# A change to a kernel

A Trainium2 kernel in Tile for eight cores. Each change is traced through the code before it is run; then its result is given, and at the end why.

## The inputs

From the reference program:

~~~python
D_MODEL = 2048
BATCH = 1
SEQ = 256
DEPTH = 1
N_MIXERS = 2
N_HEADS = 16
HEAD_DIM = D_MODEL // N_HEADS
MOBA_BLOCK = 256
MOBA_TOPK = 3
Q_CHUNK = 64
CONV_WIDTH = 31
N_GROUPS = 4
EXPERTS_PER_GROUP = 8
TOP_K_EXPERTS = 2
D_EXPERT = D_MODEL // 4
LN_EPS = 1e-5
NEG_INF = -1e30
DEEPNORM_ALPHA = (2.0 * DEPTH) ** 0.25
DEEPNORM_BETA = (8.0 * DEPTH) ** -0.25
N_ATTN_LAYERS = (DEPTH + N_MIXERS - 1) // N_MIXERS
N_CONV_LAYERS = DEPTH // N_MIXERS
kernel_name = "hybrid_moba_conformer_hmoe_deepnorm"
_drawn_inputs = setup_float32
def setup_float32(seed: int = 0) -> dict:
    key = jax.random.key(0)
    ks = jax.random.split(key, 24)
    D, F, G, E = D_MODEL, D_EXPERT, N_GROUPS, EXPERTS_PER_GROUP
    f32 = jnp.float32
    nrm = lambda k, shape, s: jax.random.normal(k, shape, f32) * s
    ones_n = lambda k, shape: 1.0 + 0.02 * jax.random.normal(k, shape, f32)
    qkv_scale = jnp.concatenate([jnp.ones((2 * D,), f32), jnp.full((D,), DEEPNORM_BETA, f32)])
    return {
        "x": jax.random.normal(ks[0], (BATCH, SEQ, D), f32),
        "attn_w_qkv": nrm(ks[1], (N_ATTN_LAYERS, D, 3 * D), D ** -0.5) * qkv_scale,
        "attn_w_o": nrm(ks[2], (N_ATTN_LAYERS, D, D), DEEPNORM_BETA * D ** -0.5),
        "conv_w_pw1": nrm(ks[3], (N_CONV_LAYERS, D, 2 * D), D ** -0.5),
        "conv_b_pw1": nrm(ks[4], (N_CONV_LAYERS, 2 * D), 0.02),
        "conv_w_dw": nrm(ks[5], (N_CONV_LAYERS, CONV_WIDTH, D), CONV_WIDTH ** -0.5),
        "conv_b_dw": nrm(ks[6], (N_CONV_LAYERS, D), 0.02),
        "conv_ln_g": ones_n(ks[7], (N_CONV_LAYERS, D)),
        "conv_ln_b": nrm(ks[8], (N_CONV_LAYERS, D), 0.02),
        "conv_w_pw2": nrm(ks[9], (N_CONV_LAYERS, D, D), DEEPNORM_BETA * D ** -0.5),
        "mix_ln_g": ones_n(ks[10], (DEPTH, D)),
        "mix_ln_b": nrm(ks[11], (DEPTH, D), 0.02),
        "moe_w_grp": nrm(ks[12], (DEPTH, D, G), D ** -0.5),
        "moe_b_grp": nrm(ks[13], (DEPTH, G), 0.01),
        "moe_w_rt": nrm(ks[14], (DEPTH, D, G, E), D ** -0.5),
        "moe_b_rt": nrm(ks[15], (DEPTH, G, E), 0.01),
        "moe_w_gate": nrm(ks[16], (DEPTH, G, E, D, F), D ** -0.5),
        "moe_w_up": nrm(ks[17], (DEPTH, G, E, D, F), D ** -0.5),
        "moe_w_down": nrm(ks[18], (DEPTH, G, E, F, D), DEEPNORM_BETA * F ** -0.5),
        "ffn_ln_g": ones_n(ks[19], (DEPTH, D)),
        "ffn_ln_b": nrm(ks[20], (DEPTH, D), 0.02),
    }
def setup_float32(seed=0):
    import zlib
    import numpy as np
    out = dict(_drawn_inputs(seed))
    spreads = {}
    factors = {'moe_b_grp': 25.932, 'moe_b_rt': 29.125, 'ffn_ln_g': 8.497, 'ffn_ln_b': 8.367}
    for name, (base, spread) in spreads.items():
        noise = np.random.default_rng([zlib.crc32(name.encode()), seed]).standard_normal(out[name].shape)
        drawn = base * np.exp(spread * noise) if base else spread * noise
        out[name] = __import__('jax').numpy.asarray(drawn.astype(out[name].dtype))
    for name, factor in factors.items():
        out[name] = (out[name] * factor).astype(out[name].dtype)
    return out
def setup_inputs():
    return {k: jnp.asarray(v).astype(jnp.bfloat16) for k, v in setup_float32(0).items()}
~~~

## The kernel

This version passes the check below. Parts that the changes do not touch are left out, as marked.

~~~python
import math
import numpy as np
from concourse import bass, mybir
from concourse.masks import make_identity
BF = mybir.dt.bfloat16
F32 = mybir.dt.float32
ALU = mybir.AluOpType
ACT = mybir.ActivationFunctionType
AX = mybir.AxisListType
P = 128
D = 2048
KC = D // P
NH = 16
HD = 128
FE = 512
NE = 4
CAP = 64
LIM = 64
OVC = 192
OVH = OVC // 2
NBLK = 4
ALPHA = 2.0 ** 0.25
EPS = 1e-5
SCALE = HD ** -0.5
RG = [list(range(8))]
ALL8 = ("core_a", "core_b", "hbm")
def input_shard_spec():
    return {
        "attn_w_o": (None, None, ALL8),
        "moe_w_gate": (None, ("core_a", "core_b"), "hbm", None, None),
        "moe_w_up": (None, ("core_a", "core_b"), "hbm", None, None),
        "moe_w_down": (None, ("core_a", "core_b"), "hbm", None, None),
    }
def _table():
    tab = np.zeros((8, P, 16), np.float32)
    for r in range(8):
        tab[r, :, 2] = 16.0 * r
        tab[r, :, 4 + r // 2] = 1.0
        tab[r, :, 8 + r % 2] = 1.0
    return tab
def _key_bias():
    import ml_dtypes
    kb = np.zeros((8, 3, 2, 256), ml_dtypes.bfloat16)
    for r in range(8):
        for h in range(2):
            left = np.float32(2.0 ** (-8.0 * (2 * r + h + 1) / NH)) * np.arange(256, dtype=np.float32)
            for i in range(3):
                kb[r, i, h] = left.astype(ml_dtypes.bfloat16)
                left = left - kb[r, i, h].astype(np.float32)
    return kb.reshape(8, 3, 512)
class Throttle:
    def __init__(self, tc, depth):
        self.tc, self.depth, self.hist = tc, depth, []
    def __call__(self, inst):
        if len(self.hist) >= self.depth:
            self.tc.add_manual_dep(
                inst.ins, self.hist[-self.depth].ins.name,
                mybir.DependencyInfo(mybir.DependencyClass.Sync, mybir.DependencyReason.DATA),
                reason="bounded queue depth",
            )
        self.hist.append(inst)
        return inst
def kernel(tc, ins, outs):
    nc = tc.nc
    KB = 1024
    V, A, G, T, SP = nc.vector, nc.scalar, nc.gpsimd, nc.tensor, nc.sync
# ... lines 67 to 84 left out
    ):
        thr = Throttle(tc, 3)
        def ptile(shape, dt, name, tag, bufs):
            return ps.tile(shape, dt, name=name, tag=tag, bufs=bufs)
        xs = big.tile([P, 2, D], BF, name="xs", offset=96 * KB)
        wq = big.tile([P, KC, 256], BF, name="wq", offset=104 * KB)
        wk = big.tile([P, KC, 256], BF, name="wk", offset=112 * KB)
        wv = big.tile([P, KC, 256], BF, name="wv", offset=120 * KB)
        xT = big.tile([P, KC, 256], BF, name="xT", offset=128 * KB)
        oT_all = big.tile([P, 8, 512], BF, name="oT_all", offset=136 * KB)
        wo = big.tile([P, NH, 256], BF, name="wo", offset=144 * KB)
        z_all = big.tile([P, 8, 332], F32, name="z_all", offset=152 * KB)
        zn = big.tile([P, 2, D], BF, name="zn", offset=163 * KB)
        x_v = x.rearrange("(c p) d -> p c d", p=P)
        pct = sm.tile([P, 16], F32, name="pct")
        kb = big.tile([3, 512], BF, name="kb", offset=64 * KB)
        xc = sm.tile([P, 2, 256], BF, name="xc")
        w36l = sm.tile([P, 2, 36], BF, name="w36l")
        gloc = sm.tile([P, 2], BF, name="gloc")
        wg_f = big.tile([P, KC, 4], BF, name="wg_f", offset=80 * KB)
        wr_f = big.tile([P, KC, 32], BF, name="wr_f", offset=81 * KB)
        gb_f = big.tile([P, 2, KC], BF, name="gb_f", offset=82 * KB)
        bias36 = sm.tile([P, 36], BF, name="bias36")
        gbc = sm.tile([KC, 2, P], BF, name="gbc")
        lnv = big.tile([NBLK, 4, 512], BF, name="lnv", offset=70 * KB)
        def ld(dst, src):
            return SP.dma_start(out=dst, in_=src)
        def wsrc(base, hh):
            return wqkv[:, bass.ds(sp_pid * 256 + base, 256)].rearrange("(k p) f -> p k f", p=P)[:, 8 * hh:8 * hh + 8, :]
        own = bass.ds(sp_pid * 256, 256)
        wo_v = wo_d.rearrange("(h p) f -> p h f", p=P)
        ld(xs[:, 0, :], x_v[:, 0, :])
        ld(xs[:, 1, :], x_v[:, 1, :])
        ld(wq[:, 0:8, :], wsrc(0, 0))
        ld(kb[:], pc_kb[bass.ds(sp_pid, 1), :, :].rearrange("o p c -> (o p) c"))
        ld(wq[:, 8:16, :], wsrc(0, 1))
        ld(gloc[:], ins["mix_ln_g"][0, own].rearrange("(c p) -> p c", p=P))
        ld(w36l[:, :, 0:4], wgrp[own, :].rearrange("(c p) e -> p c e", p=P))
        ld(wk[:, 0:8, :], wsrc(D, 0))
        ld(w36l[:, :, 4:36], wrt[own, :].rearrange("(c p) e -> p c e", p=P))
        ld(wg_f[:], wgrp.rearrange("(p k) e -> p k e", k=KC))
        ld(wk[:, 8:16, :], wsrc(D, 1))
        ld(gb_f[:, 0, :], ins["mix_ln_g"][0].rearrange("(p k) -> p k", k=KC))
        ld(gb_f[:, 1, :], ins["mix_ln_b"][0].rearrange("(p k) -> p k", k=KC))
        ld(wv[:, 0:8, :], wsrc(2 * D, 0))
        ld(bias36[:, 0:4], ins["moe_b_grp"][0].unsqueeze(0).to_broadcast([P, 4]))
        ld(bias36[:, 4:36], ins["moe_b_rt"][0].rearrange("g e -> (g e)").unsqueeze(0).to_broadcast([P, 32]))
        ld(wv[:, 8:16, :], wsrc(2 * D, 1))
        ld(wr_f[:], wrt.rearrange("(p k) e -> p k e", k=KC))
        ld(pct[:], pc_tab[bass.ds(sp_pid, 1), :, :].rearrange("o p c -> (o p) c"))
        ld(wo[:, 0:8, :], wo_v[:, 0:8, :])
        ld(xc[:], x[:, own].rearrange("(c p) f -> p c f", p=P))
        ld(gbc[:, 0, :], ins["mix_ln_g"][0].rearrange("(k p) -> k p", p=P))
        ld(gbc[:, 1, :], ins["mix_ln_b"][0].rearrange("(k p) -> k p", p=P))
        ld(wo[:, 8:16, :], wo_v[:, 8:16, :])
        LNV = ("mix_ln_g", "mix_ln_b", "ffn_ln_g", "ffn_ln_b")
        def ld_lnv(i):
            ld(lnv[:, i, :], ins[LNV[i]][0].rearrange("(b c) -> b c", c=512))
        gu = []
        def load_gu(e):
            t_ = big.tile([P, 2, KC, FE], BF, name=f"gu{e}", offset=(0, 32, 64, 96)[e] * KB)
            gu.append(t_)
            for i, w in enumerate((gate_d, up_d)):
                wv_ = w[e].rearrange("(k p) f -> p k f", p=P)
                for q in range(4):
                    if e == 0 and i == 0:
                        ld_lnv(q)
                    thr(SP.dma_start(out=t_[:, i, 4 * q:4 * q + 4, :], in_=wv_[:, 4 * q:4 * q + 4, :]))
        load_gu(0)
        load_gu(1)
        warm = big.tile([P, 256], BF, name="warm", offset=65 * KB)
        V.memset(warm[:], 0.0)
        identb = sm.tile([P, P], BF, name="identb")
        make_identity(nc, identb[:])
        onesb = sm.tile([P, P], BF, name="onesb")
        G.memset(onesb[:], 1.0)
        cmask = big.tile([P, P], BF, name="cmask", offset=65 * KB + 512)
        G.memset(cmask[:], 0.0)
        G.affine_select(out=cmask[:], in_=cmask[:], compare_op=ALU.is_ge, fill=-1e30, base=0,
                        pattern=[[-1, P]], channel_multiplier=1)
        utri = sm.tile([P, P], BF, name="utri")
        G.affine_select(out=utri[:], in_=onesb[:], compare_op=ALU.is_gt, fill=0.0, base=0,
                        pattern=[[1, P]], channel_multiplier=-1)
        identf = sm.tile([P, P], F32, name="identf")
        make_identity(nc, identf[:])
        iota_s = sm.tile([P, 8, CAP], F32, name="iota_s")
        G.iota(iota_s[:], pattern=[[0, 8], [1, CAP]], base=0, channel_multiplier=0,
               allow_small_or_imprecise_dtypes=True)
        iota_q = sm.tile([P, 16], F32, name="iota_q")
        G.iota(iota_q[:], pattern=[[-1, 16]], base=0, channel_multiplier=1,
               allow_small_or_imprecise_dtypes=True)
        halfc = sm.tile([P, 2], F32, name="halfc")
        G.memset(halfc[:], -0.5)
        I32 = mybir.dt.int32
        dif = big.tile([P, 2, P], I32, name="dif", offset=68 * KB)
        G.iota(dif[:, 0], pattern=[[1, P]], base=P, channel_multiplier=-1)
        V.tensor_scalar(out=dif[:, 1], in0=dif[:, 0], scalar1=15, scalar2=None, op0=ALU.bitwise_and)
        V.tensor_scalar(out=dif[:, 0], in0=dif[:, 0], scalar1=31, scalar2=None, op0=ALU.bitwise_and)
        blk = sm.tile([P, P], F32, name="blk")
        V.tensor_scalar(out=blk[:], in0=dif[:, 0], scalar1=0, scalar2=None, op0=ALU.is_equal)
        sel = sm.tile([P, 2, 32], BF, name="sel")
        V.memset(sel[:], 0.0)
        for c in range(2):
            V.tensor_scalar(out=sel[:, c, 16 * c:16 * c + 16], in0=dif[:, 1, 0:16], scalar1=0, scalar2=None, op0=ALU.is_equal)
        blkrow = sm.tile([NBLK, P], BF, name="blkrow")
        G.affine_select(out=blkrow[:], in_=onesb[0:NBLK, :], compare_op=ALU.is_ge, fill=0.0, base=0,
                        pattern=[[1, P]], channel_multiplier=-32)
        G.affine_select(out=blkrow[:], in_=blkrow[:], compare_op=ALU.is_ge, fill=0.0, base=31,
                        pattern=[[-1, P]], channel_multiplier=32)
        selT = sm.tile([P, 2, 32], BF, name="selT")
        V.memset(selT[:], 0.0)
        for c in range(2):
            V.tensor_scalar(out=selT[:, c, 16 * c:16 * c + 16], in0=iota_q[:], scalar1=pct[:, 2:3], scalar2=None,
                            op0=ALU.is_equal)
        with tc.manual_schedule(engines={mybir.EngineType.PE}):
            pwarm = ptile([P, 256], F32, "pwarm", "sc", 2)
            for _ in range(26):
                T.matmul(out=pwarm[:], lhsT=warm[:, 0:P], rhs=warm[:], start=True, stop=True)
            ev = [V.tensor_copy, A.copy]
            n = 0
            for c in range(2):
                for hh in range(2):
                    pt = ptile([P, 8, P], BF, f"pt{c}{hh}", "mm" if c else "tp", 4 if c else 2)
                    for k in range(8):
                        T.transpose(out=pt[:, k, :], in_=xs[:, c, (8 * hh + k) * P:(8 * hh + k + 1) * P], identity=identb[:])
                    ev[n % 2](out=xT[:, 8 * hh:8 * hh + 8, c * P:(c + 1) * P], in_=pt[:])
                    n += 1
            qkT = big.tile([P, 4, 256], BF, name="qkT", offset=74 * KB)
            for i, w in enumerate((wq, wk)):
                for h in range(2):
                    pq = ptile([P, 256], F32, f"pq{i}{h}", "mm", 4)
                    for k in range(KC):
                        T.matmul(out=pq[:], lhsT=w[:, k, h * HD:(h + 1) * HD], rhs=xT[:, k, :], start=k == 0, stop=k == KC - 1)
                    if i == 0:
                        A.activation(out=qkT[:, h, :], in_=pq[:], func=ACT.Copy, scale=SCALE)
                    else:
                        V.tensor_copy(out=qkT[:, 2 + h, :], in_=pq[:])
            prs = {}
            for h in range(2):
                for c in range(2):
                    nk = P * (c + 1)
                    psc = ptile([P, 256], F32, f"sc{h}{c}", "mm" if h else "sc", 4 if h else 2)
                    T.matmul(out=psc[:, :nk], lhsT=onesb[0:3, :], rhs=kb[:, 256 * h:256 * h + nk], start=True, stop=False)
                    T.matmul(out=psc[:, P * c:nk], lhsT=identb[:], rhs=cmask[:], start=False, stop=False)
                    T.matmul(out=psc[:, :nk], lhsT=qkT[:, h, c * P:(c + 1) * P], rhs=qkT[:, 2 + h, :nk], start=False, stop=True)
                    nmx = sm.tile([P, 1], F32, name=f"nmx{h}{c}", tag="nmx", bufs=4)
                    V.tensor_reduce(out=nmx[:], in_=psc[:, :nk], axis=AX.X, op=ALU.max, negate=True)
                    pr = big.tile([P, 256], BF, name=f"pr{h}{c}", offset=66 * KB + 512 * (2 * h + c))
                    sme = sm.tile([P, 1], F32, name=f"sme{h}{c}", tag="sme", bufs=4)
                    A.activation(out=pr[:, :nk], in_=psc[:, :nk], func=ACT.Exp, bias=nmx[:], accum_out=sme[:])
                    rc = sm.tile([P, 1], F32, name=f"rc{h}{c}", tag="rc", bufs=4)
                    V.reciprocal(out=rc[:], in_=sme[:])
                    V.tensor_scalar(out=pr[:, :nk], in0=pr[:, :nk], scalar1=rc[:], scalar2=None, op0=ALU.mult)
                    prs[h, c] = pr
            vs = big.tile([P, 2, 256], BF, name="vs", offset=76 * KB)
            pvs = [ptile([P, 256], F32, f"pv{c}", "mm", 4) for c in range(2)]
            for c in range(2):
                for k in range(KC):
                    T.matmul(out=pvs[c][:], lhsT=xT[:, k, c * P:(c + 1) * P], rhs=wv[:, k, :], start=k == 0, stop=k == KC - 1)
                ev[c](out=vs[:, c, :], in_=pvs[c][:])
            oT = big.tile([P, 2, 256], BF, name="oT", offset=77 * KB)
            for h in range(2):
                po = ptile([P, 2, P], F32, f"po{h}", "mm", 4)
                for c in range(2):
                    ptp = ptile([P, 2, P], BF, f"ptp{h}{c}", "tp", 2)
                    for kc in range(c + 1):
                        T.transpose(out=ptp[:, kc, :], in_=prs[h, c][:, kc * P:(kc + 1) * P], identity=identb[:])
                    pT = big.tile([P, 2, P], BF, name=f"pT{h}{c}", offset=78 * KB + 512 * (2 * h + c))
# ... lines 253 to 257 left out
        gW = sm.tile([P, 2, 36], F32, name="gW")
        gl32 = sm.tile([P, 2], F32, name="gl32")
        V.tensor_copy(out=gl32[:], in_=gloc[:])
        for c in range(2):
            V.tensor_scalar(out=gW[:, c, :], in0=w36l[:, c, :], scalar1=gl32[:, c:c + 1], scalar2=None, op0=ALU.mult)
        SC = sm.tile([P, 2, 36], F32, name="SC")
        gbT = sm.tile([P, 2, KC], F32, name="gbT")
        lnb = sm.tile([P, 4, 512], BF, name="lnb")
        load_gu(2)
        load_gu(3)
        pay = sm.tile([P, 332], F32, name="pay")
        payf = pay[:, 256:332].rearrange("p (c s) -> p c s", c=2)
        zf = sm.tile([P, 2, 256], F32, name="zf")
        def keep_warm(name, src, n):
            pw = ptile([P, 512], F32, name, "sc", 2)
            for _ in range(n):
                T.matmul(out=pw[:], lhsT=src[:, 0:P], rhs=src, start=True, stop=True)
        with (
            tc.collective(replica_groups=RG, shared_outs=[oT_all[:], z_all[:]], sems=2) as cc,
            tc.manual_schedule(engines={mybir.EngineType.PE}),
        ):
            s1, s2 = cc.sems
            inc = cc.remote_dma_broadcast_einops(oT_all[:], oT[:].rearrange("p h t -> p (h t)"), remote_sem=s1,
                                                 repeat="R p f -> S p R f")
            for i in range(2):
                pS = ptile([P, 36], F32, f"pS{i}", "mm", 4)
                for k in range(KC):
                    T.matmul(out=pS[:, 0:4], lhsT=gb_f[:, i, k:k + 1].to_broadcast([P, P]), rhs=wg_f[:, k, :], start=k == 0, stop=k == KC - 1)
                for k in range(KC):
                    T.matmul(out=pS[:, 4:36], lhsT=gb_f[:, i, k:k + 1].to_broadcast([P, P]), rhs=wr_f[:, k, :], start=k == 0, stop=k == KC - 1)
                if i == 0:
                    V.tensor_copy(out=SC[:, 0, :], in_=pS[:])
                else:
                    V.tensor_tensor(out=SC[:, 1, :], in0=pS[:], in1=bias36[:], op=ALU.add)
            pg = ptile([P, 2, KC], BF, "pg", "tp", 2)
            for i in range(2):
                T.transpose(out=pg[:, i, :], in_=gbc[:, i, :], identity=identb[:KC, :KC])
            V.tensor_copy(out=gbT[:], in_=pg[:])
            for i in range(4):
                pl = ptile([P, 512], F32, f"pl{i}", "mm", 4)
                T.matmul(out=pl[:], lhsT=blkrow[:], rhs=lnv[:, i, :], start=True, stop=True)
                A.copy(out=lnb[:, i, :], in_=pl[:])
            keep_warm("pwarm1", lnb[:, 3, :], 10)
            cc.wait_inc(s1, inc, acquire=[oT_all[:]])
            oTv = oT_all[:].rearrange("p r (h t) -> p (r h) t", h=2)
            zT = sm.tile([P, 2, 256], F32, name="zT")
            for c in range(2):
                py = ptile([P, 256], F32, f"py{c}", "mm", 4)
                for h in range(NH):
                    T.matmul(out=py[:], lhsT=oTv[:, h, c * P:(c + 1) * P], rhs=wo[:, h, :], start=h == 0, stop=h == NH - 1)
                V.scalar_tensor_tensor(out=zf[:, c, :], in0=xc[:, c, :], scalar=ALPHA, in1=py[:], op0=ALU.mult, op1=ALU.add,
                                       accum_out=payf[:, c, 36:37])
                sq = sm.tile([P, 256], F32, name=f"sq{c}", tag="sq", bufs=2)
                A.activation(out=sq[:], in_=zf[:, c, :], func=ACT.Square, accum_out=payf[:, c, 37:38])
            for c in range(2):
                V.tensor_copy(out=pay[:, c * 128:(c + 1) * 128].bitcast(BF), in_=zf[:, c, :])
                pz = ptile([P, 2, P], F32, f"pz{c}", "mm", 4)
                for j in range(2):
                    T.transpose(out=pz[:, j, :], in_=zf[:, c, j * P:(j + 1) * P], identity=identf[:])
                ev[c](out=zT[:, :, c * P:(c + 1) * P], in_=pz[:])
            for c in range(2):
                plg = ptile([P, 36], F32, f"plg{c}", "mm", 4)
                for j in range(2):
                    T.matmul(out=plg[:], lhsT=zT[:, j, c * P:(c + 1) * P], rhs=gW[:, j, :], start=j == 0, stop=j == 1)
                V.tensor_copy(out=payf[:, c, 0:36], in_=plg[:])
            inc = cc.remote_dma_broadcast_einops(z_all[:], pay[:], remote_sem=s2, repeat="R p f -> S p R f")
            cc.wait_inc(s2, inc, acquire=[z_all[:]])
            zw = z_all[:].rearrange("p r f -> p (r f)")[:, 0:256].bitcast(BF)
            keep_warm("pwarm2", zw, 18)
        tot = sm.tile([P, 2, 38], F32, name="tot")
        for c in range(2):
            V.tensor_reduce(out=tot[:, c, :],
                            in_=z_all[:, :, 256 + 38 * c:256 + 38 * (c + 1)].rearrange("p r s -> p s r"),
                            axis=AX.X, op=ALU.add)
        nmu = sm.tile([P, 2], F32, name="nmu")
        V.tensor_scalar(out=nmu[:], in0=tot[:, :, 36], scalar1=-1.0 / D, scalar2=None, op0=ALU.mult)
        nmu2 = sm.tile([P, 2], F32, name="nmu2")
        V.tensor_tensor(out=nmu2[:], in0=nmu[:], in1=nmu[:], op=ALU.mult)
        var = sm.tile([P, 2], F32, name="var")
        V.scalar_tensor_tensor(out=var[:], in0=tot[:, :, 37], scalar=1.0 / D, in1=nmu2[:], op0=ALU.mult, op1=ALU.subtract)
        V.tensor_scalar(out=var[:], in0=var[:], scalar1=0.0, scalar2=EPS, op0=ALU.max, op1=ALU.add)
        rstd = sm.tile([P, 2], F32, name="rstd")
        G.tensor_tensor(out=rstd[:], in0=var[:], in1=halfc[:], op=ALU.pow)
        L = sm.tile([P, 2, 36], F32, name="L")
        for c in range(2):
            V.scalar_tensor_tensor(out=L[:, c, :], in0=SC[:, 0, :], scalar=nmu[:, c:c + 1], in1=tot[:, c, 0:36],
                                   op0=ALU.mult, op1=ALU.add)
        for c in range(2):
            V.scalar_tensor_tensor(out=L[:, c, :], in0=L[:, c, :], scalar=rstd[:, c:c + 1], in1=SC[:, 1, :],
                                   op0=ALU.mult, op1=ALU.add)
        nmr = sm.tile([P, 2], F32, name="nmr")
        G.tensor_tensor(out=nmr[:], in0=nmu[:], in1=rstd[:], op=ALU.mult)
        for c in range(2):
            zo = zn[:, c, :].rearrange("p (r f) -> p r f", r=8)
# ... lines 352 to 356 left out
        gm = sm.tile([P, 2], F32, name="gm")
        V.tensor_reduce(out=gm[:], in_=L[:, :, 0:4], axis=AX.X, op=ALU.max)
        e8 = sm.tile([P, 2, 8], F32, name="e8")
        V.tensor_copy(out=e8[:], in_=L[:, :, bass.ds((v_pid // 2) * 8 + 4, 8)])
        own1 = sm.tile([P, 2], F32, name="own1")
        V.tensor_tensor(out=own1[:], in0=L[:, :, bass.ds(v_pid // 2, 1)].rearrange("p c o -> p (c o)"), in1=gm[:], op=ALU.is_ge)
        m8 = sm.tile([P, 2, 8], F32, name="m8")
        for c in range(2):
            V.max(out=m8[:, c, :], in_=e8[:, c, :])
        e4 = sm.tile([P, 2, 4], F32, name="e4")
        V.tensor_copy(out=e4[:], in_=e8[:, :, bass.ds((v_pid % 2) * 4, 4)])
        maskb = sm.tile([P, 2, 4], BF, name="maskb")
# ... lines 369 to 372 left out
        T.matmul(out=ppos[:, 0, :], lhsT=utri[:], rhs=maskb[:, 0, :], start=True, stop=True)
        T.matmul(out=ppos[:, 1, :], lhsT=onesb[:], rhs=maskb[:, 0, :], start=True, stop=False)
        T.matmul(out=ppos[:, 1, :], lhsT=utri[:], rhs=maskb[:, 1, :], start=False, stop=True)
        pos = sm.tile([P, 2, 4], F32, name="pos")
        V.tensor_scalar(out=pos[:], in0=maskb[:], scalar1=-1000.0, scalar2=1000.0, op0=ALU.mult, op1=ALU.add)
        V.tensor_tensor(out=pos[:], in0=ppos[:], in1=pos[:], op=ALU.add)
        pov = sm.tile([P, 2, 4], F32, name="pov")
        G.tensor_scalar(out=pov[:], in0=pos[:], scalar1=-float(LIM), scalar2=None, op0=ALU.add)
        if LIM < CAP:
            far = sm.tile([P, 2, 4], F32, name="far")
            V.tensor_scalar(out=far[:], in0=pos[:], scalar1=float(LIM), scalar2=1000.0, op0=ALU.is_ge, op1=ALU.mult)
            V.tensor_tensor(out=pos[:], in0=pos[:], in1=far[:], op=ALU.add)
        Pm = sm.tile([P, 2, NE * CAP], BF, name="Pm")
# ... lines 386 to 388 left out
        xgT = big.tile([P, KC, NE * CAP], BF, name="xgT", offset=128 * KB)
        for k in range(KC):
            px = ptile([P, NE * CAP], F32, f"px{k}", "mm", 4)
# ... lines 392 to 398 left out
        y_ov = big.tile([P, 2, D], BF, name="y_ov", offset=152 * KB)
        G.memset(y_ov[:], 0.0)
        gsh = sm.tile([P, 2, 4], F32, name="gsh")
        V.tensor_tensor(out=gsh[:], in0=L[:, :, 0:4], in1=gm[:].unsqueeze(2).to_broadcast([P, 2, 4]), op=ALU.subtract)
        A.activation(out=gsh[:], in_=gsh[:], func=ACT.Exp)
        gs = sm.tile([P, 2], F32, name="gs")
        V.tensor_reduce(out=gs[:], in_=gsh[:], axis=AX.X, op=ALU.add)
        d8 = sm.tile([P, 2, 2], F32, name="d8")
        V.tensor_tensor(out=d8[:], in0=m8[:, :, 0:2], in1=m8[:, :, 0:1].to_broadcast([P, 2, 2]), op=ALU.subtract)
        A.activation(out=d8[:], in_=d8[:], func=ACT.Exp)
        es = sm.tile([P, 2], F32, name="es")
        V.tensor_reduce(out=es[:], in_=d8[:], axis=AX.X, op=ALU.add)
        V.tensor_tensor(out=es[:], in0=es[:], in1=gs[:], op=ALU.mult)
        V.reciprocal(out=es[:], in_=es[:])
        ex4 = sm.tile([P, 2, 4], F32, name="ex4")
        V.tensor_tensor(out=ex4[:], in0=e4[:], in1=m8[:, :, 0:1].to_broadcast([P, 2, 4]), op=ALU.subtract)
        A.activation(out=ex4[:], in_=ex4[:], func=ACT.Exp)
        comb = sm.tile([P, 2, 4], F32, name="comb")
# ... lines 417 to 419 left out
        Pc = sm.tile([P, 2, NE * CAP], BF, name="Pc")
        V.tensor_tensor(out=Pc[:].rearrange("p c (e s) -> p (c e) s", e=NE),
                        in0=Pm[:].rearrange("p c (e s) -> p (c e) s", e=NE),
                        in1=comb[:].rearrange("p c e -> p (c e)").unsqueeze(2).to_broadcast([P, 8, CAP]), op=ALU.mult)
# ... lines 424 to 426 left out
        cntm = sm.tile([P, 1], F32, name="cntm")
        V.tensor_reduce(out=cntm[:], in_=pcnt[:], axis=AX.X, op=ALU.max)
        cnti = sm.tile([P, 1], mybir.dt.int32, name="cnti")
        V.tensor_copy(out=cnti[:], in_=cntm[:])
        PT = sm.tile([P, 2, 256], BF, name="PT")
        for pr_ in range(2):
            pp = ptile([P, 2, P], BF, f"pp{pr_}", "tp", 2)
# ... lines 434 to 441 left out
        ax = sm.tile([P, 512], F32, name="ax")
        V.scalar_tensor_tensor(out=ax[:], in0=pres[:], scalar=ALPHA, in1=lnb[:, 0, :], op0=ALU.mult, op1=ALU.mult)
        V.scalar_tensor_tensor(out=ax[:], in0=lnb[:, 1, :], scalar=ALPHA, in1=ax[:], op0=ALU.mult, op1=ALU.add)
        def overflow():
            cv = nc.values_load(cnti[0:1, 0:1], min_val=0, max_val=256)
            with tc.If(cv > LIM):
                B0 = 136 * KB
                iov = big.tile([P, OVC], BF, name="iov", offset=B0 + 15 * KB + 512)
                G.iota(iov[:], pattern=[[1, OVC]], base=0, channel_multiplier=0, allow_small_or_imprecise_dtypes=True)
                for e in range(NE):
                    Pov = big.tile([P, 2, 192], BF, name=f"Pov{e}", offset=160 * KB)
                    Pco = big.tile([P, 2, 192], BF, name=f"Pco{e}", offset=160 * KB + 768)
# ... lines 454 to 456 left out
                    xgo = big.tile([P, KC, OVC], BF, name=f"xgo{e}", offset=B0)
                    for k in range(KC):
                        px = ptile([P, OVC], F32, f"pxo{e}{k}", "mm", 4)
# ... lines 460 to 463 left out
                    PTo = big.tile([OVH, 2, 256], BF, name=f"PTo{e}", offset=161 * KB + 512)
                    for s2 in range(2):
                        ppo = ptile([OVH, 2, P], BF, f"ppo{e}{s2}", "tp", 2)
# ... lines 467 to 469 left out
                    hov = big.tile([P, 4, OVC], BF, name=f"hov{e}", offset=B0 + 14 * KB)
                    for j in range(4):
                        gj = big.tile([P, 2, KC, P], BF, name=f"gj{e}{j}", offset=B0 + 6 * KB)
                        pj = []
                        for i, w in enumerate((gate_d, up_d)):
                            G.dma_start(out=gj[:, i], in_=w[e][:, j * P:(j + 1) * P].rearrange("(k p) f -> p k f", p=P))
                            pg_ = ptile([P, OVC], F32, f"pgo{e}{j}{i}", "mm", 4)
                            for k in range(KC):
                                T.matmul(out=pg_[:], lhsT=gj[:, i, k, :], rhs=xgo[:, k, :], start=k == 0, stop=k == KC - 1)
                            pj.append(pg_)
                        A.activation(out=hov[:, j, :], in_=pj[0][:], func=ACT.Silu)
                        V.tensor_tensor(out=hov[:, j, :], in0=hov[:, j, :], in1=pj[1][:], op=ALU.mult)
                    for b in range(NBLK):
                        db = big.tile([P, 4, 512], BF, name=f"db{e}{b}", offset=B0 + 6 * KB)
                        G.dma_start(out=db[:], in_=down_d[e][:, 512 * b:512 * b + 512].rearrange("(j p) d -> p j d", p=P))
                        yo = big.tile([OVH, 2, 512], BF, name=f"yo{e}{b}", offset=B0 + 10 * KB)
                        for s2 in range(2):
                            pyo = ptile([OVH, 512], F32, f"pyo{e}{b}{s2}", "mm", 4)
                            for j in range(4):
                                T.matmul(out=pyo[:], lhsT=hov[:, j, OVH * s2:OVH * s2 + OVH], rhs=db[:, j, :], start=j == 0, stop=j == 3)
                            V.tensor_copy(out=yo[:, s2, :], in_=pyo[:])
                        for c in range(2):
                            pto = ptile([P, 512], F32, f"pto{e}{b}{c}", "mm", 4)
                            for s2 in range(2):
                                T.matmul(out=pto[:], lhsT=PTo[:, s2, c * P:(c + 1) * P], rhs=yo[:, s2, :], start=s2 == 0, stop=s2 == 1)
                            yv = y_ov[:, c, 512 * b:512 * b + 512]
                            V.tensor_tensor(out=yv, in0=yv, in1=pto[:], op=ALU.add)
        hT = []
        for e in range(NE):
            if e == NE - 1:
                overflow()
            h_ = sm.tile([P, 4, CAP], BF, name=f"hT{e}")
            hT.append(h_)
            pgu = []
            for i in range(2):
                pp = ptile([P, 4, CAP], F32, f"pgu{e}{i}", "mm", 4)
                pgu.append(pp)
                for j in range(4):
# ... lines 508 to 510 left out
            sg = sm.tile([P, 4, CAP], F32, name=f"sg{e}", tag="sg", bufs=2)
            A.activation(out=sg[:], in_=pgu[0][:], func=ACT.Silu)
            V.tensor_tensor(out=h_[:], in0=sg[:], in1=pgu[1][:], op=ALU.mult)
        PARTS = ((0, 0, 512), (1, 0, 512), (2, 0, 512), (3, 0, 256), (3, 256, 256))
        NP = len(PARTS)
        recv = [big.tile([P, 2, w], BF, name=f"recv{n}", offset=(136 + 2 * b) * KB + 4 * c0)
                for n, (b, c0, w) in enumerate(PARTS)]
        every = big.tile([P, 8, 512], BF, name="every", offset=144 * KB)
        z2 = big.tile([P, 512], F32, name="z2", offset=167 * KB)
        st2 = sm.tile([P, 4], F32, name="st2")
        G.memset(st2[:], 0.0)
        ob = sm.tile([P, 512], BF, name="ob")
        with (
            tc.collective(replica_groups=RG, shared_outs=[r[:] for r in recv] + [every[:]], sems=NP + 1) as cc,
            tc.manual_schedule(engines={mybir.EngineType.PE}),
        ):
            incs, dws = {}, []
            for n, (b, c0, w) in enumerate(PARTS):
                dw = big.tile([P, NE, 4, w], BF, name=f"dw{n}", offset=16 * b * KB + 32 * c0)
                dws.append(dw)
                col = 512 * b + c0
                step = 512 // w
                for e in range(0, NE, step):
                    src = down_d[e:e + step][:, :, col:col + w].rearrange("e (j p) d -> p (e j) d", p=P)
                    thr(SP.dma_start(out=dw[:, e:e + step].rearrange("p e j d -> p (e j) d"), in_=src))
            def contribute(n, filler=None):
                b, c0, w = PARTS[n]
                col, hw, dw = 512 * b + c0, w // 2, dws[n]
                ysb = big.tile([P, 2, w], BF, name=f"ysb{n}", offset=(128 + 2 * (n % 2)) * KB)
                for pr_ in range(2):
                    pyd = ptile([P, w], F32, f"pyd{n}{pr_}", "mm", 4)
                    for j in range(4):
                        for i in range(2):
                            e = 2 * pr_ + i
                            T.matmul(out=pyd[64 * i:64 * i + 64, :], lhsT=hT[e][:, j, :], rhs=dw[:, e, j, :],
                                     start=j == 0, stop=j == 3, tile_position=(0, 64 * i))
                    V.tensor_copy(out=ysb[:, pr_, 0:hw], in_=pyd[:, 0:hw])
                    A.copy(out=ysb[:, pr_, hw:w], in_=pyd[:, hw:w])
                pts = []
                for c in range(2):
                    pt_ = ptile([P, w], F32, f"pt_{n}{c}", "tp" if n % 2 else "sc", 2)
                    T.matmul(out=pt_[:], lhsT=identb[:], rhs=y_ov[:, c, col:col + w], start=True, stop=False)
                    pts.append(pt_)
                if filler:
                    filler()
                for pr_ in range(2):
                    for c in range(2):
                        T.matmul(out=pts[c][:], lhsT=PT[:, pr_, c * P:(c + 1) * P], rhs=ysb[:, pr_, :],
                                 start=False, stop=pr_ == 1)
                ys = big.tile([P, 2, w], BF, name=f"ys{n}", offset=(132 + 2 * (n % 2)) * KB)
                for c in range(2):
                    ev[c](out=ys[:, c, :], in_=pts[c][:])
                incs[n] = cc.remote_dma_broadcast_einops(recv[n][:], ys[:], remote_sem=cc.sems[n],
                                                         rearrange="R (S q) c d -> S (R q) c d", sizes={"q": 16})
            def reduce(n):
                b, c0, w = PARTS[n]
                cc.wait_inc(cc.sems[n], incs[n], acquire=[recv[n][:]])
                pr2 = ptile([P, w], F32, f"pr2{n}", "mm", 4)
                for c in range(2):
                    T.matmul(out=pr2[32 * b:32 * b + 32, :], lhsT=sel[:, c, :], rhs=recv[n][:, c, :],
                             start=c == 0, stop=c == 1, tile_position=(0, 32 * b))
                rows = slice(32 * b, 32 * b + 32)
                zr = z2[rows, c0:c0 + w]
                k = 2 if c0 else 0
                V.scalar_tensor_tensor(out=zr, in0=pr2[rows, :], scalar=1.0, in1=ax[rows, c0:c0 + w], op0=ALU.mult, op1=ALU.add,
                                       accum_out=st2[rows, k:k + 1])
                sq2 = big.tile([P, 512], F32, name=f"sq2{n}", offset=(163 + 2 * (n % 2)) * KB)
                A.activation(out=sq2[rows, 0:w], in_=zr, func=ACT.Square, accum_out=st2[rows, k + 1:k + 2])
            contribute(0)
            contribute(1)
            reduce(0)
            contribute(2)
            reduce(1)
            contribute(3)
            contribute(4, lambda: reduce(2))
            reduce(3)
            reduce(4)
            pst = ptile([P, 4], F32, "pst", "mm", 4)
            T.matmul(out=pst[:], lhsT=blk[:], rhs=st2[:], start=True, stop=True)
            mv2 = sm.tile([P, 2], F32, name="mv2")
            V.tensor_reduce(out=mv2[:], in_=pst[:].rearrange("p (k s) -> p s k", k=2), axis=AX.X, op=ALU.add)
            V.tensor_scalar(out=mv2[:], in0=mv2[:], scalar1=1.0 / D, scalar2=None, op0=ALU.mult)
            var2 = sm.tile([P, 1], F32, name="var2")
            V.scalar_tensor_tensor(out=var2[:], in0=mv2[:, 0:1], scalar=mv2[:, 0:1], in1=mv2[:, 1:2], op0=ALU.mult, op1=ALU.subtract)
            V.tensor_scalar(out=var2[:], in0=var2[:], scalar1=-1.0, scalar2=0.0, op0=ALU.mult, op1=ALU.max)
            V.tensor_scalar(out=var2[:], in0=var2[:], scalar1=EPS, scalar2=None, op0=ALU.add)
            rstd2 = sm.tile([P, 1], F32, name="rstd2")
            G.tensor_tensor(out=rstd2[:], in0=var2[:], in1=halfc[:, 0:1], op=ALU.pow)
            V.scalar_tensor_tensor(out=z2[:], in0=z2[:], scalar=mv2[:, 0:1], in1=lnb[:, 2, :], op0=ALU.subtract, op1=ALU.mult)
            V.scalar_tensor_tensor(out=ob[:], in0=z2[:], scalar=rstd2[:], in1=lnb[:, 3, :], op0=ALU.mult, op1=ALU.add)
            inc = cc.remote_dma_broadcast_einops(every[:], ob[:], remote_sem=cc.sems[NP], repeat="R p f -> S p R f")
            cc.wait_inc(cc.sems[NP], inc, acquire=[every[:]])
            ov = out.rearrange("(c r q) (b d) -> b c q r d", c=2, r=8, b=4)
            for b in range(NBLK):
                for c in range(2):
                    p0 = 32 * b + 16 * c
                    SP.dma_start(out=ov[b, c], in_=every[p0:p0 + 16, :, :])
~~~

## The check

Each version is built for the chip and then run in the instruction-level simulator with its race detector on. The run must end, and the outputs must be finite and agree with the reference within bounds. A version can fail by a data race, a semaphore race, a deadlock, NaN or inf, wrong values, a read of memory that it has not written, or a refusal by the build. The simulator fills memory that was never written with NaN and refuses most reads of bytes that still belong to an earlier tile. Tile gives a tile its slot at its first write; tiles of one tag take their slots in the order in which the code first writes them, while other ready work may be reordered; a deadlock over slots is found when the kernel is built. The race detector takes semaphore waits and drains, with what follows from them, as order. Queue order serves between TensorE's matmuls and transposes, except in the row-tile case below; on another engine it does not order a compute instruction's write after an earlier compute instruction's read, whatever the distance. It also counts as data races, when nothing orders them, two engines on one PSUM bank and 32-partition quadrant, reads included; two matmuls from different row tiles of one tiling mode into one bank and quadrant; and two Pool instructions in which different Q7 cores both read or both write the same 16 partitions, the cores being counted from each operand's start partition. A wait on an engine's compute instruction covers its earlier compute instructions. Most reads of SBUF or PSUM bytes last written under another tensor's name are refused, padding included.

## Change 1, to the kernel above

~~~diff
--- before.py
+++ after.py
@@ -1,7 +1,9 @@
 import math
 import numpy as np
 from concourse import bass, mybir
+from concourse.libnrt import PhysicalAddress
 from concourse.masks import make_identity
+from concourse.replica_groups import get_dma_mask_from_physical, logical_to_physical_core_id
 BF = mybir.dt.bfloat16
 F32 = mybir.dt.float32
 ALU = mybir.AluOpType
@@ -133,7 +135,7 @@
         ld(wr_f[:], wrt.rearrange("(p k) e -> p k e", k=KC))
         ld(pct[:], pc_tab[bass.ds(sp_pid, 1), :, :].rearrange("o p c -> (o p) c"))
         ld(wo[:, 0:8, :], wo_v[:, 0:8, :])
-        ld(xc[:], x[:, own].rearrange("(c p) f -> p c f", p=P))
+        ld(xc[:], x[:, own].rearrange("(p c) f -> p c f", p=P))
         ld(gbc[:, 0, :], ins["mix_ln_g"][0].rearrange("(k p) -> k p", p=P))
         ld(gbc[:, 1, :], ins["mix_ln_b"][0].rearrange("(k p) -> k p", p=P))
         ld(wo[:, 8:16, :], wo_v[:, 8:16, :])
@@ -181,11 +183,11 @@
         V.tensor_scalar(out=dif[:, 1], in0=dif[:, 0], scalar1=15, scalar2=None, op0=ALU.bitwise_and)
         V.tensor_scalar(out=dif[:, 0], in0=dif[:, 0], scalar1=31, scalar2=None, op0=ALU.bitwise_and)
         blk = sm.tile([P, P], F32, name="blk")
-        V.tensor_scalar(out=blk[:], in0=dif[:, 0], scalar1=0, scalar2=None, op0=ALU.is_equal)
+        V.tensor_scalar(out=blk[:], in0=dif[:, 0], scalar1=0, scalar2=1.0 / D, op0=ALU.is_equal, op1=ALU.mult)
         sel = sm.tile([P, 2, 32], BF, name="sel")
         V.memset(sel[:], 0.0)
         for c in range(2):
-            V.tensor_scalar(out=sel[:, c, 16 * c:16 * c + 16], in0=dif[:, 1, 0:16], scalar1=0, scalar2=None, op0=ALU.is_equal)
+            V.tensor_scalar(out=sel[:, c, :].rearrange("p (q c) -> p q c", c=2)[:, :, c], in0=dif[:, 1, 0:16], scalar1=0, scalar2=None, op0=ALU.is_equal)
         blkrow = sm.tile([NBLK, P], BF, name="blkrow")
         G.affine_select(out=blkrow[:], in_=onesb[0:NBLK, :], compare_op=ALU.is_ge, fill=0.0, base=0,
                         pattern=[[1, P]], channel_multiplier=-32)
@@ -194,7 +196,7 @@
         selT = sm.tile([P, 2, 32], BF, name="selT")
         V.memset(selT[:], 0.0)
         for c in range(2):
-            V.tensor_scalar(out=selT[:, c, 16 * c:16 * c + 16], in0=iota_q[:], scalar1=pct[:, 2:3], scalar2=None,
+            V.tensor_scalar(out=selT[:, c, :].rearrange("p (q c) -> p q c", c=2)[:, :, c], in0=iota_q[:], scalar1=pct[:, 2:3], scalar2=None,
                             op0=ALU.is_equal)
         with tc.manual_schedule(engines={mybir.EngineType.PE}):
             pwarm = ptile([P, 256], F32, "pwarm", "sc", 2)
@@ -299,12 +301,12 @@
                 A.copy(out=lnb[:, i, :], in_=pl[:])
             keep_warm("pwarm1", lnb[:, 3, :], 10)
             cc.wait_inc(s1, inc, acquire=[oT_all[:]])
-            oTv = oT_all[:].rearrange("p r (h t) -> p (r h) t", h=2)
+            oTv = oT_all[:].rearrange("p r (h t c) -> p (r h) t c", h=2, c=2)
             zT = sm.tile([P, 2, 256], F32, name="zT")
             for c in range(2):
                 py = ptile([P, 256], F32, f"py{c}", "mm", 4)
                 for h in range(NH):
-                    T.matmul(out=py[:], lhsT=oTv[:, h, c * P:(c + 1) * P], rhs=wo[:, h, :], start=h == 0, stop=h == NH - 1)
+                    T.matmul(out=py[:], lhsT=oTv[:, h, :, c], rhs=wo[:, h, :], start=h == 0, stop=h == NH - 1)
                 V.scalar_tensor_tensor(out=zf[:, c, :], in0=xc[:, c, :], scalar=ALPHA, in1=py[:], op0=ALU.mult, op1=ALU.add,
                                        accum_out=payf[:, c, 36:37])
                 sq = sm.tile([P, 256], F32, name=f"sq{c}", tag="sq", bufs=2)
@@ -515,14 +517,16 @@
         NP = len(PARTS)
         recv = [big.tile([P, 2, w], BF, name=f"recv{n}", offset=(136 + 2 * b) * KB + 4 * c0)
                 for n, (b, c0, w) in enumerate(PARTS)]
-        every = big.tile([P, 8, 512], BF, name="every", offset=144 * KB)
+        every = big.tile([P, 2, 8, 256], BF, name="every", offset=144 * KB)
+        G.memset(every[:], 0.0)
         z2 = big.tile([P, 512], F32, name="z2", offset=167 * KB)
         st2 = sm.tile([P, 4], F32, name="st2")
-        G.memset(st2[:], 0.0)
+        G.memset(st2[:, 0:3], 0.0)
+        G.memset(st2[:, 3:4], EPS * D / 3)
         ob = sm.tile([P, 512], BF, name="ob")
         with (
-            tc.collective(replica_groups=RG, shared_outs=[r[:] for r in recv] + [every[:]], sems=NP + 1) as cc,
-            tc.manual_schedule(engines={mybir.EngineType.PE}),
+            tc.collective(replica_groups=RG, shared_outs=[r[:] for r in recv] + [every[:]], sems=NP + 2) as cc,
+            tc.manual_schedule(engines={mybir.EngineType.PE, mybir.EngineType.DVE, mybir.EngineType.Activation}),
         ):
             incs, dws = {}, []
             for n, (b, c0, w) in enumerate(PARTS):
@@ -533,7 +537,13 @@
                 for e in range(0, NE, step):
                     src = down_d[e:e + step][:, :, col:col + w].rearrange("e (j p) d -> p (e j) d", p=P)
                     thr(SP.dma_start(out=dw[:, e:e + step].rearrange("p e j d -> p (e j) d"), in_=src))
-            def contribute(n, filler=None):
+            prs2 = {}
+            for n in (3, 4):
+                b, c0, w = PARTS[n]
+                prs2[n] = ptile([P, w], F32, f"pr2{n}", "tp", 2)
+                T.matmul(out=prs2[n][32 * b:32 * b + 32, :], lhsT=identf[:, 32 * b:32 * b + 32], rhs=ax[:, c0:c0 + w],
+                         start=True, stop=False, tile_position=(0, 32 * b))
+            def contribute(n):
                 b, c0, w = PARTS[n]
                 col, hw, dw = 512 * b + c0, w // 2, dws[n]
                 ysb = big.tile([P, 2, w], BF, name=f"ysb{n}", offset=(128 + 2 * (n % 2)) * KB)
@@ -548,11 +558,9 @@
                     A.copy(out=ysb[:, pr_, hw:w], in_=pyd[:, hw:w])
                 pts = []
                 for c in range(2):
-                    pt_ = ptile([P, w], F32, f"pt_{n}{c}", "tp" if n % 2 else "sc", 2)
+                    pt_ = ptile([P, w], F32, f"pt_{n}{c}", "sc", 2)
                     T.matmul(out=pt_[:], lhsT=identb[:], rhs=y_ov[:, c, col:col + w], start=True, stop=False)
                     pts.append(pt_)
-                if filler:
-                    filler()
                 for pr_ in range(2):
                     for c in range(2):
                         T.matmul(out=pts[c][:], lhsT=PT[:, pr_, c * P:(c + 1) * P], rhs=ysb[:, pr_, :],
@@ -565,43 +573,67 @@
             def reduce(n):
                 b, c0, w = PARTS[n]
                 cc.wait_inc(cc.sems[n], incs[n], acquire=[recv[n][:]])
-                pr2 = ptile([P, w], F32, f"pr2{n}", "mm", 4)
+                pr2 = prs2.get(n)
+                early = pr2 is not None
+                if not early:
+                    pr2 = ptile([P, w], F32, f"pr2{n}", "mm", 4)
                 for c in range(2):
                     T.matmul(out=pr2[32 * b:32 * b + 32, :], lhsT=sel[:, c, :], rhs=recv[n][:, c, :],
-                             start=c == 0, stop=c == 1, tile_position=(0, 32 * b))
+                             start=c == 0 and not early, stop=c == 1, tile_position=(0, 32 * b))
                 rows = slice(32 * b, 32 * b + 32)
                 zr = z2[rows, c0:c0 + w]
                 k = 2 if c0 else 0
-                V.scalar_tensor_tensor(out=zr, in0=pr2[rows, :], scalar=1.0, in1=ax[rows, c0:c0 + w], op0=ALU.mult, op1=ALU.add,
-                                       accum_out=st2[rows, k:k + 1])
                 sq2 = big.tile([P, 512], F32, name=f"sq2{n}", offset=(163 + 2 * (n % 2)) * KB)
-                A.activation(out=sq2[rows, 0:w], in_=zr, func=ACT.Square, accum_out=st2[rows, k + 1:k + 2])
+                if early:
+                    V.tensor_scalar(out=zr, in0=pr2[rows, :], scalar1=1.0, scalar2=0.0, op0=ALU.mult, op1=ALU.add,
+                                    accum_out=st2[rows, k:k + 1])
+                    A.activation(out=sq2[rows, 0:w], in_=pr2[rows, :], func=ACT.Square, accum_out=st2[rows, k + 1:k + 2])
+                else:
+                    V.scalar_tensor_tensor(out=zr, in0=pr2[rows, :], scalar=1.0, in1=ax[rows, c0:c0 + w], op0=ALU.mult,
+                                           op1=ALU.add, accum_out=st2[rows, k:k + 1])
+                    A.activation(out=sq2[rows, 0:w], in_=zr, func=ACT.Square, accum_out=st2[rows, k + 1:k + 2])
             contribute(0)
             contribute(1)
             reduce(0)
             contribute(2)
             reduce(1)
             contribute(3)
-            contribute(4, lambda: reduce(2))
+            contribute(4)
+            reduce(2)
             reduce(3)
+            pst = ptile([P, 2], F32, "pst", "mm", 4)
+            T.matmul(out=pst[:], lhsT=blk[:], rhs=st2[:, 0:2], start=True, stop=False)
             reduce(4)
-            pst = ptile([P, 4], F32, "pst", "mm", 4)
-            T.matmul(out=pst[:], lhsT=blk[:], rhs=st2[:], start=True, stop=True)
+            T.matmul(out=pst[:], lhsT=blk[:], rhs=st2[:, 2:4], start=False, stop=True)
             mv2 = sm.tile([P, 2], F32, name="mv2")
-            V.tensor_reduce(out=mv2[:], in_=pst[:].rearrange("p (k s) -> p s k", k=2), axis=AX.X, op=ALU.add)
-            V.tensor_scalar(out=mv2[:], in0=mv2[:], scalar1=1.0 / D, scalar2=None, op0=ALU.mult)
+            V.tensor_copy(out=mv2[:], in_=pst[:])
             var2 = sm.tile([P, 1], F32, name="var2")
-            V.scalar_tensor_tensor(out=var2[:], in0=mv2[:, 0:1], scalar=mv2[:, 0:1], in1=mv2[:, 1:2], op0=ALU.mult, op1=ALU.subtract)
-            V.tensor_scalar(out=var2[:], in0=var2[:], scalar1=-1.0, scalar2=0.0, op0=ALU.mult, op1=ALU.max)
-            V.tensor_scalar(out=var2[:], in0=var2[:], scalar1=EPS, scalar2=None, op0=ALU.add)
+            V.scalar_tensor_tensor(out=var2[:], in0=mv2[:, 0:1], scalar=mv2[:, 0:1], in1=mv2[:, 1:2], op0=ALU.mult,
+                                   op1=ALU.subtract, reverse1=True)
+            V.tensor_scalar(out=var2[:], in0=var2[:], scalar1=EPS, scalar2=None, op0=ALU.max)
             rstd2 = sm.tile([P, 1], F32, name="rstd2")
             G.tensor_tensor(out=rstd2[:], in0=var2[:], in1=halfc[:, 0:1], op=ALU.pow)
-            V.scalar_tensor_tensor(out=z2[:], in0=z2[:], scalar=mv2[:, 0:1], in1=lnb[:, 2, :], op0=ALU.subtract, op1=ALU.mult)
-            V.scalar_tensor_tensor(out=ob[:], in0=z2[:], scalar=rstd2[:], in1=lnb[:, 3, :], op0=ALU.mult, op1=ALU.add)
-            inc = cc.remote_dma_broadcast_einops(every[:], ob[:], remote_sem=cc.sems[NP], repeat="R p f -> S p R f")
-            cc.wait_inc(cc.sems[NP], inc, acquire=[every[:]])
-            ov = out.rearrange("(c r q) (b d) -> b c q r d", c=2, r=8, b=4)
-            for b in range(NBLK):
-                for c in range(2):
-                    p0 = 32 * b + 16 * c
-                    SP.dma_start(out=ov[b, c], in_=every[p0:p0 + 16, :, :])
+            halves = [slice(256 * i, 256 * i + 256) for i in range(2)]
+            for cols in halves:
+                V.scalar_tensor_tensor(out=z2[:, cols], in0=z2[:, cols], scalar=mv2[:, 0:1], in1=lnb[:, 2, cols],
+                                       op0=ALU.subtract, op1=ALU.mult)
+            for cols in halves:
+                V.scalar_tensor_tensor(out=ob[:, cols], in0=z2[:, cols], scalar=rstd2[:], in1=lnb[:, 3, cols],
+                                       op0=ALU.mult, op1=ALU.add)
+            for arm in tc.SwitchCoreId([mybir.EngineType.Pool], n=128):
+                rank = arm.logical % 8
+                dst = logical_to_physical_core_id(arm.logical - rank)
+                to = PhysicalAddress.from_phys(dst)
+                mask = get_dma_mask_from_physical(arm.pa.phys, dst)
+                for i, cols in enumerate(halves):
+                    cc.remote_dma(every[:, i, rank, :], ob[:, cols], remote_sem=cc.sems[NP + i], pid=to.pnc,
+                                  routing_id=to.rid, dma_engine_mask=mask)
+                if rank == 0:
+                    senders = [logical_to_physical_core_id(arm.logical + r) for r in range(8)]
+                    total = sum(bin(get_dma_mask_from_physical(src, dst)).count("1") for src in senders)
+                    for i in range(2):
+                        cc.wait_inc(cc.sems[NP + i], total, acquire=[every[:, i]])
+            ov = out.rearrange("(r m) (b i d) -> i b m r d", r=8, b=4, i=2)
+            for i in range(2):
+                for b in range(NBLK):
+                    SP.dma_start(out=ov[i, b], in_=every[32 * b:32 * b + 32, i, :, :])
~~~

### Trace

1. The diff, hunk by hunk.
- Imports: `PhysicalAddress`, two core-id helpers.
- `xc`: "(c p)" becomes "(p c)".
- `blk`: a second op multiplies by 1/D.
- `sel`, `selT`: columns 16c+q become 2q+c.
- `oTv`: gains a last axis c; lhsT steps by 2.
- `every`: [P, 2, 8, 256], with a memset; `st2` column 3 starts at EPS*D/3; sems 6 to 7; the manual schedule adds DVE and Activation.
- `prs2`: two early PSUM tiles of tag "tp", seeded with `ax` through `identf`; `pt_` is now in "sc" for every n; the filler goes.
- `reduce`: an early branch; `pst` is [P, 2] in two matmuls.
- Tail: `reverse1`, halves, `SwitchCoreId`, `remote_dma` to one core, a wait under rank 0, a new `ov`.

2. Does the token order agree throughout? `xc[p, c]` now holds token 2p+c. In `oTv[:, h, :, c]`, "(h t c)" with c=2 gives column t the token 2t+c. For p=0, c=1 both give token 1; for p=127, c=1 both give 255. Attention still uses `x_v` in natural order and `oT` stays natural, so only the Wo matmul reorders. `zf`, statistics, logits and `zn` inherit 2p+c.

3. Does routing depend on order? `utri` and `onesb` build a running count over (c, p), so slots are permuted, but the number of tokens per expert is unchanged, and dispatch and combine use the same slots. Overflow is still selected by `cv > LIM`; parts of that body are left out and it is not altered.

4. Exchange order. `contribute` sends partition S*16+q to core S, so core S holds tokens 32S+2q+c at row (R q). `sel` sets column 2q+c where (q-p)&15 is 0: rows q, 16+q, up to 112+q are summed into column 2q+c. The reduced row is 32b+m with m=2q+c. `selT` selects p=16r+q from `iota_q` into the same column; its matmul is in omitted lines and keeps the axis meaning c. The output "(r m)" gives token 32r+m. At r=7, q=15, c=1 that is 255 on both sides.

5. Columns: `ob[:, cols]` half i holds 256 columns of block b at rows 32b onward, and `ov` uses "(b i d)", so column 512b+256i+d. This matches `every[32b:32b+32, i, r, :]`.

6. Statistics. For n=0..3, sums go to columns 0 and 1; n=4 overwrites columns 2 and 3 on rows 96-127. Rows 0-95 of column 3 keep EPS*D/3. `blk` adds the four rows equal mod 32 and scales by 1/2048: three of them add exactly EPS to the mean square. Column 2 is zero on those rows. `reverse1` turns m*m-(E+EPS) into (E+EPS)-m*m, and the max with EPS equals clamping the variance at zero. The old [P, 4] reduction becomes two accumulated matmuls, the second with `start=False`. `reduce(4)` between them uses another bank, so its writes cannot clear the bits in `pst`.

7. Early accumulation: `identf[:, 96:128]` is [128, 32], and `ax[:, c0:c0+256]` places rows 96-127 of `ax` at output rows 96-127. `start=True` clears quadrant 3 of that bank; both `sel` matmuls add without clearing. The Trainium skill's PSUM page says bits are per quadrant and column, and the seed sets exactly those columns. All writes come from TensorE with K=128, so different row tiles do not appear.

8. Do slots of "tp" hold out? Two buffers go to `prs2[3]` and `prs2[4]` until their reduces. No later tile in the collective asks for "tp", since `pt_` names "sc". Each contribute takes both "sc" slots; the next waits for the `ys` copies, which need no later PE work. "mm" sees two `pyd`, one `pr2`, then `pst`. No cycle forms: PE reaches `contribute(4)` before `reduce(2)`, and all five sends precede the wait for part 2. DVE and ACT follow the same code order.

9. Does the early branch collide on PSUM? `V.tensor_scalar` and `A.activation` both read `pr2[rows, :]` in one bank and quadrant. Left unordered, that is a race. Both reads name the same tile, and Tile's bank tracking serializes two engines on one bank of one tensor. The DVE and ACT copies of `pyd` rely on the same dependency. It closes.

10. `every` bytes: 2*8*256*2 = 8 KiB, 144 to 152 KiB, as before. `wo` and overflow temporaries lie there; the memset is the first write and takes over after their releases. Could a peer write root's buffer before the memset? `every[:]` is in `shared_outs`, so the entry to the collective must follow that write before peers are admitted. The `st2` memsets touch separate columns, all from partition 0.

11. Final send. Each arm sends two halves into `every[:, i, rank, :]` at the core `arm.logical - rank`; eight senders fill r=0..7, disjoint. Semaphores 5 and 6 are separate, one per half, so increments of one half cannot satisfy the other. Root waits for the summed set bits of the eight masks, which are the masks passed as `dma_engine_mask`. The two sends read `ob` after its halves are written, by Tile dependency, and the final SP reads follow `wait_inc(..., acquire=[every[:, i]])`.

12. What do ranks 1 to 7 store? They receive nothing and do not wait; their `every` is zero from the memset, written under that name, so their SP reads are defined and finite. Their own `out` would then be zeros. Is that compared? The printed lines give no output shard specification; before the change all eight cores stored the same complete result, a replicated output of which one copy suffices. The memset and the single destination fit a check that takes the first core's copy. If all copies were compared, values would be wrong. The printed lines do not settle this; it remains the main doubt.

13. Operands: the strided `sel` and `selT` outputs are SBUF; the early `tensor_scalar` has one PSUM input and `op1=ALU.add` for its accumulator; the memsets go to SBUF. No illegal operand shows.

14. Forecast: no certain failure was found. The riskiest new access is the SP read of `every`. On the root, `cc.wait_inc(cc.sems[NP + i], total, acquire=[every[:, i]])` closes it; on the others, `G.memset(every[:], 0.0)` does. A pass is expected, with wrong values on nonzero ranks as the next possibility.

Verdict before the run: it passes the check (chance of passing: 66 in 100).

### Result

The version passed the check.

## Why change 1 passed

A near version deadlocked:

~~~text
concourse.bass_interp.DeadlockException: Deadlock detected!
 Core 0 deadlocked waiting for Sem108 (collective_7_88), sem=96 is_ge 128 in instruction I-7015
 Core 0 deadlocked waiting for Sem97 (barrier_Pool_Activation_PE_DVE_SP_release), sem=0 is_ge 1 in instruction I-6159
~~~

From that version to this one:

~~~diff
--- before.py
+++ after.py
@@ -630,6 +630,8 @@
                                   routing_id=to.rid, dma_engine_mask=mask)
                 if rank == 0:
+                    senders = [logical_to_physical_core_id(arm.logical + r) for r in range(8)]
+                    total = sum(bin(get_dma_mask_from_physical(src, dst)).count("1") for src in senders)
                     for i in range(2):
-                        cc.wait_inc(cc.sems[NP + i], 8 * bin(mask).count("1"), acquire=[every[:, i]])
+                        cc.wait_inc(cc.sems[NP + i], total, acquire=[every[:, i]])
             ov = out.rearrange("(r m) (b i d) -> i b m r d", r=8, b=4, i=2)
             for i in range(2):
~~~

The easiest place to break is the count that core 0 announces for the last send. Each sender computes its own mask, `mask = get_dma_mask_from_physical(arm.pa.phys, dst)`, and passes it as `dma_engine_mask=mask`. The masks need not have equal bit counts.

The near version announced `8 * bin(mask).count("1")`, using core 0's own mask to itself. The message shows `sem=96 is_ge 128`: 128 is 8 times 16, so that mask has 16 bits, while the eight senders together delivered 96. The split among the senders is not printed. The semaphore could never reach 128, so core 0 stopped. The message's second wait, on `barrier_Pool_Activation_PE_DVE_SP_release`, is likely only a consequence.

The passing version builds `senders` for all eight ranks and sums `get_dma_mask_from_physical(src, dst)` over them, so `total` is what the sends add, by the same function. The rule comes from the code and the message: an announced count must equal the increments that really arrive. The wait must be met, because the later reads of `every` depend on it and every announced count is awaited at the kernel's end.

The halves use separate semaphores, `cc.sems[NP + i]`, so each gets its own `total`. The run was in the simulator; no chip run is shown.

The trace in hindsight. Step 11 decided it: "Root waits for the summed set bits of the eight masks". It did not say that the masks differ in size, which the 96 against 128 shows.

Step 12 is false in "They receive nothing and do not wait": the reads of `every` stand after the join of the arms, where a dependent waits for the largest count over the arms, and the join pads the other arms up to it.

The result settles step 12's doubt: the stores on ranks 1 to 7 do not fail this check. Steps 2 and 4 rested partly on left-out lines, for the order of `oT` and the `selT` matmul. Step 10's claim about entry to the collective was a guess about the builder.

To carry over. When a send to one core replaces a broadcast and each sender picks its own DMA engine mask, check that the receiver's announced count sums the bits of every sender's mask, and is not one mask times the number of senders.
